# A change to a kernel

A Trainium2 kernel in Tile. Each change is traced through the code before it is run; then its result is given, and at the end why.

## The inputs

From the reference program:

~~~python
D_MODEL = 1024
BATCH = 1
SEQ = 256
DEPTH = 2
GRID_W = 64
CTX_LEN = 256
N_ATT_HEADS = 4
ATT_HEAD_DIM = 64
ATT_V_DIM = 2 * ATT_HEAD_DIM
QK_WIDTH = N_ATT_HEADS * 2 * ATT_HEAD_DIM
ATT_WIDTH = N_ATT_HEADS * ATT_V_DIM
CONV_WIDTH = D_MODEL // 4
CONV_WIDTH_K = 3
FOURIER_WIDTH = D_MODEL // 4
FOURIER_GROUPS = 4
FOURIER_GROUP_DIM = FOURIER_WIDTH // FOURIER_GROUPS
MIX_WIDTH = ATT_WIDTH + CONV_WIDTH + FOURIER_WIDTH
IN_WIDTH = 2 * QK_WIDTH + ATT_WIDTH + 3 * CONV_WIDTH + FOURIER_WIDTH
SPLITS = (QK_WIDTH, 2 * QK_WIDTH, 2 * QK_WIDTH + ATT_WIDTH,
          2 * QK_WIDTH + ATT_WIDTH + CONV_WIDTH,
          2 * QK_WIDTH + ATT_WIDTH + 2 * CONV_WIDTH,
          2 * QK_WIDTH + ATT_WIDTH + 3 * CONV_WIDTH)
D_FF = 4 * D_MODEL
Q_BLOCK = 128
ROPE_BASE = 10000.0
LN_EPS = 1e-5
RMS_EPS = 1e-5
DEEPNORM_ALPHA = (2 * DEPTH) ** 0.25
DEEPNORM_BETA = (8 * DEPTH) ** -0.25
N_A_LAYERS = DEPTH // 2
N_B_LAYERS = DEPTH - N_A_LAYERS
SSM_WIDTH = D_MODEL
def setup_inputs(seed=0):
    out = dict(first_inputs(seed))
    for name, value in second_inputs(seed + 1).items():
        if name != "x":
            out[name + "_2"] = value
    return out
def setup_inputs(seed=0):
    import zlib
    import numpy as np
    out = dict(_drawn_inputs(seed))
    spreads = {}
    factors = {'b_mod': 2.73,
     'diff_lambda': 3.012,
     'subln_w': 8.0,
     'conv_b': 8.0,
     'a_norm_g_2': 8.0,
     'a_mod_b_2': 8.0,
     'a_A_re_2': 8.0,
     'a_b_glu_2': 8.0,
     'kv_norm_g_2': 8.0,
     'kv_mod_b_2': 8.0,
     'k_norm_g_2': 8.0,
     'b_norm_g_2': 8.0,
     'b_mod_b_2': 7.208,
     'q_norm_g_2': 8.0}
    for name, (base, spread) in spreads.items():
        noise = np.random.default_rng([zlib.crc32(name.encode()), seed]).standard_normal(out[name].shape)
        drawn = base * np.exp(spread * noise) if base else spread * noise
        out[name] = jnp.asarray(drawn.astype(out[name].dtype))
    for name, factor in factors.items():
        out[name] = (out[name] * factor).astype(out[name].dtype)
    return out
~~~

## The kernel

This version passes the check below. Parts that the changes do not touch are left out, as marked.

~~~python
import math
from contextlib import ExitStack
import numpy as np
import concourse.bass as bass
import concourse.tile as tile
from concourse import mybir
from concourse._compat import with_exitstack
F32 = mybir.dt.float32
F32R = mybir.dt.float32r
I32 = mybir.dt.int32
AF = mybir.ActivationFunctionType
OP = mybir.AluOpType
AX = mybir.AxisListType
PSUM = bass.MemoryType.PSUM
DRAM = bass.MemoryType.DRAM
D = 1024
KT = D // 128
N = 256
ALPHA = 4.0 ** 0.25
RAW = 5
AHEAD = 3
# ... lines 22 to 28 stand in the diff
    p = np.arange(128)
    d = p % 64
    inv = (1.0 / (np.float32(10000.0) ** (np.arange(0, 32, 2, dtype=np.float32) / np.float32(32)))).astype(np.float32)
    tok = np.arange(256)
    pos = np.where((d < 32)[:, None], (tok // 64)[None], (tok % 64)[None]).astype(np.float32)
    ang = (pos * inv[d % 16][:, None]).astype(np.float32).astype(np.float64)
    sign = np.where(d % 32 < 16, -1.0, 1.0)[:, None]
    c = {"ident": np.eye(128)}
    c["cos"], c["sin"] = np.cos(ang), np.sin(ang) * sign
    j = np.arange(64)
    a = 2 * np.pi * (np.outer(j, j) % 64) / 64
# ... lines 40 to 42 left out
    a = 2 * np.pi * (np.outer(t, t) % 256) / 256
# ... lines 44 to 63 left out
_GROUPS = (("ident", "sel3", "selq"), ("cos", "sin", "cs64"), ("c256", "s256"), ("hd2", "selh", "tri", "mask"))
# ... lines 65 to 75 left out
def program(ctx: ExitStack, tc: tile.TileContext, A, out, taps=None):
    nc = tc.nc
    V, S, G, T, SP = nc.vector, nc.scalar, nc.gpsimd, nc.tensor, nc.sync
    MU, AD, SU = OP.mult, OP.add, OP.subtract
    const = ctx.enter_context(tc.tile_pool(name="const", bufs=1))
# ... lines 81 to 84 left out
    psum = ctx.enter_context(tc.tile_pool(name="psum", bufs=4, space=PSUM))
    ctx.enter_context(tc.manual_schedule())
    def at(shape, name="at"):
        return psum.tile(shape, F32, name=name, tag="ps", bufs=4)
# ... lines 89 to 92 left out
    def small(name, n, bufs=6, dt=F32):
        return tmp.tile([128, 64], dt, name=name, tag="small", bufs=14)[:, :n]
    def slot(name, dt=F32):
        return act.tile([128, 512], dt, name=name, tag="b")
# ... lines 97 to 105 left out
    def tap(name, tiles, n=None, dst=0):
        if taps is None or name not in taps:
# ... lines 108 to 113 left out
    def run(gen):
        for whole in gen:
            if whole is not False or state["fine"]:
                pump()
    def weave(main, *lanes):
        for _ in main:
            pump()
            for f in lanes:
                next(f, None)
        for f in lanes:
            run(f)
# ... lines 125 to 127 left out
        for _ in range(state["rate"]):
# ... lines 129 to 134 left out
    def chain(*gens):
        for g in gens:
            yield from g
# ... lines 138 to 159 left out
    state = dict(loaded=0, freed=0, split=0, rate=1, ahead=0, hi=(S,), fills=0, fine=False)
    def job(key, w2d, r0, cols, order=(0, 1, 2, 3), place=True, rows=False):
# ... lines 162 to 239 left out
    def parts2(t, ps):
        return [(t[:, a * 256:a * 256 + 256], ps[a]) for a in range(2)]
    w_mod = [A["w_mod"][l] for l in range(2)]
    vgroups, pgroups = [], []
    def build_plan():
        w = {nm: [A[nm][l] for l in range(2)] for nm in ("w_in", "w_out", "w_up", "w_down")}
        def fills(n):
            for _ in range(n):
                plan.extend(pgroups[state["fills"]][1])
                state["fills"] += 1
# ... lines 250 to 263 left out
        def mlp(l):
            us = []
            for g in range(4):
                for j in range(4):
                    nm = "up" if j < 2 else "down"
# ... lines 269 to 271 left out
            for i, u in enumerate(us):
# ... lines 273 to 275 left out
                while l == 0 and vg and 36 - len(vg) < (i - 2) * 1.2:
                    plan.append(vg.pop(0))
# ... lines 278 to 283 left out
        for i in range(8):
            mg.append([Unit(w_mod[0], 512 * h, 2048 + 512 * i) for h in range(2)])
# ... lines 286 to 288 left out
        for nm, m, n, bias, cols in mats:
            for i in range(n):
                c = cols if i < 4 else cols[:1]
                g = (vgroups if nm in ("l1", "a") else pgroups)
                g.append((nm, [Unit(m, 512 * h, 512 * i) for h in range(2)], i, bias, c))
# ... lines 294 to 298 left out
        for j in range(2):
            job(("u", j), A["a_w_in_2"][0], 0, j * 512, rows=(j == 0))
            if j == 0:
                fills(NFILL[2])
        for j in range(2):
            job(("z", j), A["a_w_in_2"][0], 0, 1024 + j * 512)
        fills(NFILL[3])
# ... lines 306 to 309 left out
        kv, wb = A["kv_w_2"], A["b_w_in_2"][0]
        for j in range(2):
            job(("fk", j), kv, 0, j * 512, rows=(j == 0))
            if j == 0:
# ... lines 314 to 319 stand in the diff
            job(("bout", j), A["b_w_out_2"][0], 0, j * 512, rows=(j == 0))
    mq, mg = {}, []
    build_plan()
    C = {}
# ... lines 324 to 332 left out
    ident = C["ident"]
# ... lines 334 to 341 left out
    def vec(b, name, ap, eng=G):
# ... lines 343 to 349 left out
    x0 = [[slot("x0") for _ in range(2)] for _ in range(4)]
# ... lines 351 to 357 left out
    for nm in ("a_A_re_2", "a_A_im_2"):
# ... lines 359 to 367 left out
        for nm in ("ln1_g", "ln1_b", "ln2_g", "ln2_b"):
# ... lines 369 to 372 left out
    for nm in ("a_norm_g_2", "a_mod_b_2", "a_b_glu_2", "kv_norm_g_2", "kv_mod_b_2", "b_norm_g_2", "b_mod_b_2"):
        vec(2, nm, rows(A[nm]))
    for nm in ("k_norm_g_2", "q_norm_g_2"):
        b, o = 1, fill[1]
        a = A[nm] if len(A[nm].shape) == 2 else A[nm].rearrange("(o p) -> o p", o=1)
        for h in range(2):
            G.dma_start(vrow[o:o + 1, b, 64 * h:64 * h + 64], a)
        VI[nm] = (b, o, 1)
        fill[b] += 1
    lam_in = slot("lam_in")
    G.dma_start(lam_in, A["diff_lambda"].rearrange("(o l) f d -> o (l f d)", o=1).to_broadcast([128, 512]))
# ... lines 384 to 387 left out
    def transposed(dst, src, rows_):
        w = src.free_size()
        p = at([128, 128], "pT")
        T.transpose(p[:w, :rows_], src, ident[:rows_, :rows_])
        V.tensor_copy(dst, p[:w, :rows_])
# ... lines 393 to 395 left out
    S.activation(ce, cT, AF.Exp, scale=-1.0)
    V.tensor_scalar(ce, ce, 1.0, None, op0=AD)
# ... lines 398 to 404 left out
    def VT(name):
        b, o, n = VI[name]
        return vT[:, b, o:o + n]
    trans_vec(0)
    ldr = t256("ldr", 128)[:32].rearrange("k (g p) -> k g p", g=2)
    V.tensor_copy(ldr, ld.rearrange("k (g o) -> k g o", o=1).to_broadcast([32, 2, 64]))
    trans_vec(3)
    dt = const.tile([128, 32], F32, name="dt")
    transposed(dt, ldr.rearrange("k g p -> k (g p)"), 32)
# ... lines 414 to 420 stand in the diff
        for h, u in enumerate(units):
            raw = raw_of(u)
            for q in range(4):
# ... lines 424 to 429 stand in the diff
        p8 = at([128, 4, 3], "g8")
        for i in range(4):
# ... lines 432 to 444 stand in the diff
            for s in range(2):
                V.tensor_tensor(mods["l0"][s][:, o:o + 4], p8[:, :, s], VT("b_mod0")[:, o:o + 4], op=AD)
        return gemv(mg[i], out_, True)
    def gemv_lanes(groups, lag=4):
# ... lines 449 to 455 left out
        def end(nm, i, bias, accs):
            p = at([128, 4, 2], "g8")
            for s, a in enumerate(accs):
                for q in range(4):
                    T.matmul(p[:, q, s:s + 1], a[:, q * 128:(q + 1) * 128], ones32[:, 0:1], start=True, stop=True)
            for s in range(len(accs)):
                V.tensor_tensor(mods[nm][s][:, 4 * i:4 * i + 4], p[:, :, s], VT(bias)[:, 4 * i:4 * i + 4], op=AD)
            known[nm] = known.get(nm, 0) + 1
        n = 0
        for nm, units, i, bias, cols in groups:
            accs = [slot("ga") for _ in cols]
            for h, u in enumerate(units):
                while u.raw is None or state["freed"] < plan.index(u) - LAG:
                    yield
                for j in range(4):
                    k = 4 * h + j
                    for a, c in zip(accs, cols):
# ... lines 473 to 479 left out
                    n += len(cols)
# ... lines 481 to 497 left out
        V.tensor_scalar(t, v.bitcast(I32), 1, None, op0=OP.logical_shift_right)
# ... lines 499 to 510 left out
        for _ in rsqrt_steps(dst, v, n):
            pass
    XP = [[const.tile([128, 512], F32, name=f"xT{s}{k}") for k in range(KT // 2)] for s in range(2)]
    XT = [[XP[s][k // 2][:, k % 2 * 256:k % 2 * 256 + 256] for k in range(KT)] for s in range(2)]
    COL = (slice(0, 256), slice(256, 512))
    class Stats:
        def __init__(self, s, sums=True):
# ... lines 518 to 545 left out
        def total_ln(self):
            self.p = self.total()
        def small_ln(self):
# ... lines 549 to 561 left out
        def spread_ln(self):
# ... lines 563 to 569 left out
        def small_rms(self):
# ... lines 571 to 575 left out
        def spread_rms(self):
# ... lines 577 to 580 left out
        for m, (hi, lo, src, sc, sh) in zip(ms, parts):
# ... lines 582 to 590 left out
    def mod_split2(hl, src, k, gp, sh):
        m, hi, lo = t512("m2"), hl[0].two(k), hl[1].two(k)
# ... lines 593 to 604 left out
    class Norm:
        def __init__(self, s, st, keep, mod=None, hl=None, cols=None):
# ... lines 607 to 614 left out
        def pair(self, k):
# ... lines 616 to 631 left out
        for _ in inter(*gens):
            pass
    def inter(*gens):
        gens = list(gens)
        while gens:
            for g in list(gens):
                if next(g, DONE) is DONE:
                    gens.remove(g)
                else:
                    yield
# ... lines 642 to 650 left out
        V.scalar_tensor_tensor(t[0], sc, 1.0, g, op0=AD, op1=MU)
        V.scalar_tensor_tensor(t[1], sc, 1.0, b, op0=AD, op1=MU)
        V.tensor_tensor(t[1], t[1], sh, op=AD)
        return t
    def wide_tiles(n=512):
        if n == 512:
            return [slot("mh", F32R) for _ in range(KT)], [slot("ml", F32R) for _ in range(KT)]
        return Tiles("mh", F32R), Tiles("ml", F32R)
    def transpose_x(j):
        for k in range(4 * j, 4 * j + 4):
            p = at([128, 4, 128], "pT")
            for i in range(4):
                T.transpose(p[:, i, :], x0[i][j][:, (k % 4) * 128:(k % 4) * 128 + 128], ident)
            for s in range(2):
                S.copy(XT[s][k].rearrange("p (a b) -> p a b", a=2), p[:, 2 * s:2 * s + 2, :])
    sc1p = pair8("sc1p")
    M0 = wide_tiles()
    def first_mod(q):
        def out_(p8):
            bias = VT("b_mod0")
            for s in range(2):
                m = mods["l0"][s]
                for j in range(2):
                    c = slice(8 * j + 2 * q, 8 * j + 2 * q + 2)
                    V.tensor_tensor(m[:, c], p8[:, 2 * j:2 * j + 2, s], bias[:, c], op=AD)
                V.tensor_scalar(sc1p[s][:, 2 * q:2 * q + 2], m[:, 8 + 2 * q:10 + 2 * q], 1.0, None, op0=AD)
        yield from gemv(mq[q], out_)
        for k in (2 * q, 2 * q + 1):
            mod_split([(M0[0][k][:, COL[s]], M0[1][k][:, COL[s]], XT[s][k], sc1p[s][:, k:k + 1], mods["l0"][s][:, k:k + 1])
                       for s in range(2)], start=True)
        yield
    def attention(l, heads, q, k, v, streams, sink):
        ntok = 2 * len(streams)
        units = [(h, s, i) for h in heads for s in range(len(streams)) for i in range(2)]
        st = {}
        def scores(u):
# ... lines 687 to 703 stand in the diff
            ex, sm = st[u]
            rc = small("rc", 2)
            V.reciprocal(rc, sm)
            V.tensor_tensor(rc[:, 1:2], rc[:, 1:2], nlam[l], op=MU)
            V.tensor_scalar(ex[1], ex[1], rc[:, 1:2], None, op0=MU)
            V.scalar_tensor_tensor(ex[0], ex[0], rc[:, 0:1], ex[1], op0=MU, op1=SU)
        def turn(u):
            e = st[u][0][0]
            kt = e.free_size() // 128
            pt = at([128, kt, 128], "pT")
            for j in range(kt):
                T.transpose(pt[:, j, :], e[:, j * 128:(j + 1) * 128], ident)
            aT = slot("aT").rearrange("p (a b) -> p a b", a=4)[:, :kt, :]
            S.copy(aT, pt)
            st[u] = aT
        def values(u):
            h, s, i = u
            t = 2 * s + i
            if t == 0:
                st[h] = (slot("o").rearrange("p (a b) -> p a b", a=4), small("ss", 4))
            o, ss = st[h]
            aT, t0 = st.pop(u), streams[s][1].start // 128
            kt = aT.shape[1]
            po = at([128, 128], "po")
            for j in range(kt):
                T.matmul(po, aT[:, j, :], v[t0 + j][:, h * 128:(h + 1) * 128], start=(j == 0), stop=(j == kt - 1))
            S.copy(o[:, t, :], po)
            sq = t256("sqo", 128)
            S.activation(sq, po, AF.Square, accum_out=ss[:, t:t + 1])
        def scale(h):
            o, ss = st[h]
            vv, r = small("ov", 4), small("or", 4)
# ... lines 736 to 767 left out
    def layer(l, mh, ml, first, ns):
# ... lines 769 to 812 left out
        hi, lo = {}, {}
# ... lines 814 to 871 left out
        ALL = slice(0, 512)
        streams = [(COL[0], ALL)] + ([(COL[1], COL[1])] if ns == 2 else [])
        att = lambda heads: attention(l, heads, q, k, v, streams, sink)
        uf = gemm(("uf", l), (mxh, mxl, n, ev_to("f", "u")))
        gg = gemm(("gg", l), (mxh, mxl, n, ev_to("gb", "gc")))
        first(l, ev_q, ev_k, ev_v, att, uf, gg, fourier, conv)
        tap(f"mixh{l}", [hi[i] for i in range(8)])
        tap(f"mixl{l}", [lo[i] for i in range(8)])
        def residual(stats, gate, j, tw_=tw):
            def ev(i, ps):
                m = 4 * j + i
                whole = n == 512 and len(tw_) == 2
                for a in range(2):
                    s, r = (tw_[a], m) if whole else (tw_[0], m + a)
                    V.scalar_tensor_tensor(XT[s][r], ps[:, 256 * a:256 * a + 256] if whole else ps[a],
                                           md[s][:, gate * 8 + r:gate * 8 + r + 1],
                                           XT[s][r], op0=MU, op1=AD)
                    if stats is not None and whole:
                        stats[s].add()
                if stats is not None and not whole:
# ... lines 892 to 895 left out
        H = [[hi[i] for i in range(8)], [lo[i] for i in range(8)]]
        stats = [Stats(s) for s in tw]
        run(gemm(("out", l, 0), (*H, n, residual(stats, 2, 0))))
        M2 = wide_tiles(n)
        g1, b1 = VT(f"ln1_g{l}"), VT(f"ln1_b{l}")
        keep = keep_of(g1, b1, ALPHA)
        norms = [Norm(s, stats[s], keep, mod_of(g1, b1, md[s][:, 32:40], md[s][:, 24:32]), M2) for s in tw]
        boundary(("out", l, 1), [(*cut(H, s), 256, residual(stats, 2, 1, (s,))) for s in tw], norms)
        tap(f"ln1_{l}", XT[0])
        tap(f"ln1_{l}", XT[1], dst=256)
# ... lines 906 to 912 stand in the diff
                def ev(i, ps):
                    m = 4 * j + i
                    r = t512("r")
                    for o, p in ((r, ps),) if c.stop - c.start == 512 else parts2(r, ps):
# ... lines 917 to 923 left out
                    else:
# ... lines 925 to 928 left out
                        for o in range(2):
                            a, b = (t[:, c] for t in hh[m + o])
                            S.copy(a, r[:, o * 256:o * 256 + 256])
# ... lines 932 to 937 left out
            for j in range(2):
                key = ("up", l, g, j)
                if g == 0 and j == 0:
                    start(key, [(*cut(M2, s), 256, ev_up(0, COL[s])) for s in tw], norms)
                else:
                    run(gemm(key, (*M2, n, ev_up(j, slice(0, n)))))
            H = [[hh[i][a] for i in range(8)] for a in range(2)]
            run(gemm(("down", l, g, 0), (*H, n, residual(stats if g == 3 else None, 5, 0))))
            if g < 3:
                run(gemm(("down", l, g, 1), (*H, n, residual(None, 5, 1))))
        if l == 0:
            while known.get("l1", 0) < 12:
                pump()
            m1, M3 = mods["l1"], [wide_tiles(N), wide_tiles(N)]
            mod = [mod_of(g2, b2, m1[s][:, 8:16], m1[s][:, 0:8]) for s in tw]
            keeps = [keep_of(g2, b2, ALPHA), None]
            norms = [Norm(s, stats[s], keeps[s], mod[s], M3[s], slice(0, 256)) for s in tw]
# ... lines 955 to 957 left out
        boundary(("down", l, 3, 1), [(*cut(H, s), 256, residual(stats, 5, 1, (s,))) for s in tw], norms)
        return norms, M3
    def boundary(key, passes, norms):
        g = gemm(key, *passes)
# ... lines 962 to 968 stand in the diff
        state["ahead"], state["hi"] = 0, (S,)
        conv = lambda i: split_weights(jobs[key].first + i + 4)
        next(g)
        a.st.total_ln()
        piece(g)
        all_of(a.st.small_ln())
        conv(1)
        next(g)
        a.st.spread_ln()
        piece(g)
        all_of(a.pair(0))
        conv(2)
        piece(g)
        all_of(a.pair(2))
        conv(3)
        piece(g)
        conv(4)
        for _ in g:
# ... lines 987 to 999 stand in the diff
        b.st.total_ln()
        piece(g)
        all_of(b.st.small_ln(), chain(a.pair(4), a.pair(6)))
        piece(g)
        next(g)
        b.st.spread_ln()
        piece(g)
        all_of(b.pair(0))
        piece(g)
        all_of(b.pair(2))
    def start(key, passes, norms):
        g = gemm(key, *passes)
        if len(passes) == 2:
            norm_along(norms, g)
            for k in (4, 6):
                piece(g)
                all_of(norms[1].pair(k))
        else:
            for k in (2, 4, 6, None):
                piece(g)
                if k:
                    all_of(norms[0].pair(k))
        for _ in g:
            pump()
    sM, sO, sT = ([scratch.tile([128, w], F32, name=f"{nm}{i}") for i in range(4)]
                  for nm, w in (("sM", 2048), ("sO", 2048), ("sT", 1536)))
# ... lines 1026 to 1045 left out
        V.scalar_tensor_tensor(o, a, s, b, op0=o1, op1=o2)
# ... lines 1047 to 1062 left out
        V.tensor_tensor(o, p, e.bitcast(F32), op=MU)
# ... lines 1064 to 1069 left out
        V.tensor_tensor(r2, r, r, op=MU)
        ts(p, r2, -1.9515295891e-4, MU, 8.3321608736e-3, AD)
        V.tensor_tensor(p, p, r2, op=MU)
# ... lines 1073 to 1075 left out
        V.tensor_tensor(p, p, r2, op=MU)
# ... lines 1077 to 1079 left out
        for _ in range(2):
# ... lines 1081 to 1083 left out
        V.tensor_tensor(a, s, s, op=MU)
# ... lines 1085 to 1092 left out
        V.tensor_tensor(x, a_re, dt, op=MU)
        exp_(mag, x)
        yield
        V.tensor_tensor(th, a_im, dt, op=MU)
# ... lines 1097 to 1100 left out
        V.tensor_tensor(br, mag, c1, op=MU)
        V.tensor_tensor(bi, mag, s1, op=MU)
        ts(nr, br, -1.0, AD)
        V.tensor_tensor(den, a_re, a_re, op=MU)
        V.tensor_tensor(x, a_im, a_im, op=MU)
        V.tensor_tensor(den, den, x, op=AD)
        V.reciprocal(den, den)
        yield
        V.tensor_tensor(cr, nr, a_re, op=MU)
        V.tensor_tensor(x, bi, a_im, op=MU)
        V.tensor_tensor(cr, cr, x, op=AD)
        V.tensor_tensor(cr, cr, den, op=MU)
        yield
        V.tensor_tensor(ci, bi, a_re, op=MU)
        V.tensor_tensor(x, nr, a_im, op=MU)
        V.tensor_tensor(ci, ci, x, op=SU)
        V.tensor_tensor(ci, ci, den, op=MU)
        r4 = t32(True)
        V.tensor_tensor(r4, mag, mag, op=MU)
        V.tensor_tensor(r4, r4, r4, op=MU)
# ... lines 1121 to 1129 left out
    def over(t, p0, np_, n, lead=None):
# ... lines 1131 to 1161 left out
        V.tensor_tensor(t1, src, over(s5v[re], p0, 4, 16, 2), op=MU)
        V.tensor_tensor(t2, src, over(s5v[im], p0, 4, 16, 2), op=MU)
        V.tensor_tensor(dst[:, 0], t1[:, 0], t2[:, 1], op=SU)
        V.tensor_tensor(dst[:, 1], t1[:, 1], t2[:, 0], op=AD)
    def s5_group(a):
        p0 = 4 * a
        cn = t256("cn").rearrange("p (j d n) -> p j d n", j=2, d=2)
        for j, nm in enumerate(("a_C_re_2", "a_C_im_2")):
# ... lines 1170 to 1173 left out
        for j, nm in enumerate(("a_B_re_2", "a_B_im_2")):
            v = A[nm].rearrange("b (k g) p c -> (b g) p k c", g=2)
            for g in range(2):
                S.dma_start(bn[64 * g:64 * g + 64, j], v[g][:, p0:p0 + 4, :])
        for _ in range(WAIT):
            yield
        CA = slot("CA").rearrange("p (n j k c) -> p n j k c", n=4, j=2, k=4)
        BA = slot("BA").rearrange("p (n j k c) -> p n j k c", n=4, j=2, k=4)
        B0 = t256("B0").rearrange("p (n j k c) -> p n j k c", n=2, j=2, k=4)
        pc = at([128, 2, 128], "pT")
        for j in range(2):
            T.transpose(pc[:, j, :], cn[:, j].rearrange("p d n -> p (d n)"), ident)
        for j in range(2):
            V.tensor_copy(B0[:, 1, j], bn[:, j])
            p5 = pc[:, j, :].rearrange("p (q g c) -> p q g c", q=4, g=2)
            for h in range(2):
                S.copy(CA[64 * h:64 * h + 64, 0, j], p5[64 * h:64 * h + 64, :, h, :])
        yield
        turn_by(B0[:, 0], B0[:, 1], "cr", "ci", p0)
        yield
        for n in range(4):
            turn_by(BA[:, n], BA[:, n - 1] if n else B0[:, 0], "br", "bi", p0)
            if n < 3:
                turn_by(CA[:, n + 1], CA[:, n], "br", "bi", p0)
            yield
        return CA, BA, B0
    def s5_prepare(a, i, mats):
        CA, BA, B0 = mats
        pp = slice(2 * i, 2 * i + 2)
        cz = [slot("cz") for _ in range(2)]
        G.memset(cz[1], 0.0)
        G.memset(cz[0], 0.0)
        yield
        bz = slot("bz")
# ... lines 1208 to 1217 stand in the diff
        for h in range(2):
            l = slice(64 * h, 64 * h + 64)
            for j in range(2):
                for k in range(2):
                    G.tensor_copy(d[l, k, j, :, h, :], BA[l, 3::-1, j, 2 * i + k, :])
# ... lines 1223 to 1227 left out
        s5["ready"].append((a, i, (cz, bz)))
        yield
    def s5_multiply(a, i, ops, tag):
        cz, bz = ops
        b, o = a // 2, 2 * (a % 2) + i
        p0 = 4 * a + 2 * i
        pi = psum.tile([128, 2, 128], F32, name="pi", tag=tag, bufs=4)
        for k in range(2):
            for j in range(2):
                c = k * 256
                T.matmul(pi[:, k, :], cz[j][:, c + 128:c + 256], cz[j][:, c:c + 128], start=(j == 0), stop=(j == 1))
        pm = psum.tile([128, 4, 128], F32, name="pm", tag=tag, bufs=4)
        for k in range(4):
            T.transpose(pm[:, k, :], bz[:, k * 128:(k + 1) * 128], ident)
        ii = t256("ii").rearrange("p (k n) -> p k n", k=2)
        G.memset(ii, 0.0)
        mz = slot("mz")
# ... lines 1245 to 1255 stand in the diff
            SP.dma_start(sM[b][:, o * 512:(o + 1) * 512], mz)
        s5["evac"].append(evac)
        s5["store"].append(store)
    units = [(a, i) for a in range(8) for i in range(2)]
    s5 = dict(left=len(units), cap=2, ready=[], evac=[], store=[])
    def s5_flow():
        for a, i in units:
            if i == 0:
                mats = yield from s5_group(a)
            yield from s5_prepare(a, i, mats)
            while len(s5["ready"]) >= s5["cap"]:
                yield
    def s5_mult(tag="ps"):
        s5_store()
        if s5["ready"]:
            s5_multiply(*s5["ready"].pop(0), tag)
            s5["left"] -= 1
    def s5_evac():
        while s5["evac"]:
            s5["evac"].pop(0)()
    def s5_store():
        while s5["store"] and not s5["evac"]:
            s5["store"].pop(0)()
    def s5_side(gap):
        while s5["left"]:
            if s5["ready"]:
                for _ in range(gap):
# ... lines 1283 to 1290 left out
    def lambdas():
        for l in range(2):
            dots = const.tile([128, 2], F32, name=f"dots{l}")
            for j in range(2):
                o = l * 256 + j * 128
                sc = small("lam_s", 64)
                V.scalar_tensor_tensor(sc, lam_in[:, o:o + 64], 1.0, lam_in[:, o + 64:o + 128], op0=MU, op1=MU,
                                       accum_out=dots[:, j:j + 1])
# ... lines 1299 to 1308 left out
    def first0(l, ev_q, ev_k, ev_v, att, uf, gg, fourier, conv):
# ... lines 1310 to 1329 left out
        constants(1, "cst1", G)
# ... lines 1331 to 1333 left out
        state["rate"] = 4
        run(gv)
# ... lines 1336 to 1339 left out
        run(qk[0])
        for s in range(2):
            for k in range(KT):
                G.tensor_scalar(XT[s][k], XT[s][k], ALPHA, 0.0, op0=MU, op1=AD)
        state["rate"] = 1
# ... lines 1345 to 1347 left out
        L = chain(qk[1], uf, inter(gg, fourier()))
        next(L)
        next(L)
        weave(att(range(4)), L, chain(*(gemv_l0(i) for i in range(6))), L)
        run(inter(conv(), chain(gemv_l0(6), gemv_l0(7))))
    def first1(l, ev_q, ev_k, ev_v, att, uf, gg, fourier, conv):
        both = [Two(M1[0][a], M1[1][a]) for a in range(2)]
# ... lines 1355 to 1357 left out
        for _ in gq:
            pass
        for i in range(8):
            piece(gk)
            if i < 2:
                all_of(norms[1].pair(4 + 2 * i))
        for _ in gk:
            pass
        run(gemm(("v", 1), (*both, 512, ev_v), tok=True))
# ... lines 1367 to 1373 stand in the diff
            self.a, self.b = a, b
        def __getitem__(self, k):
            return Half(self.a[k], self.b[k])
    class Half:
# ... lines 1378 to 1382 left out
    def mlp_side(l):
        if l:
            side.append(s5_turns())
        else:
            side.append(gemv_lanes(vgroups))
    norms, M1 = layer(0, *M0, first0, 2)
    tap("ln2_0", XT[0])
    norms, _ = layer(1, *M1[0], first1, 1)
    X = XT[0]
    st = Stats(0, sums=False)
    for k in range(0, KT, 2):
        if k:
            all_of(norms[0].pair(k))
        st.add(2)
    tap("ln2_1", X)
    constants(3, "cst1", G)
    def rms_pair(st, sets, keep=None):
        def pair(k):
            t = t512("nx") if keep is None else keep.two(k)
            V.tensor_tensor(in2(t), in2(XP[0][k // 2]), over2(st.R[:, 0, :]), op=MU)
# ... lines 1403 to 1405 left out
        return pair
    def gain_of(g, sc):
        t = pair8("gain")[0]
        V.scalar_tensor_tensor(t, sc, 1.0, g, op0=AD, op1=MU)
        return t
# ... lines 1411 to 1441 stand in the diff
            S.activation(o, p, AF.Tanh, scale=0.5)
        for o, p in parts2(t, ps):
            V.scalar_tensor_tensor(o, o, 1.0, p, op0=AD, op1=MU)
    def ev_z(j):
# ... lines 1446 to 1450 left out
        return t.rearrange("p (a b) -> p a b", b=64)
    def table(src, b, n):
        t = [slot("tab") for _ in range(n)]
        for i in range(n):
# ... lines 1455 to 1461 stand in the diff
        for i in range(8):
            c, w = slice(i * 64, (i + 1) * 64), mm_[i // 2][:, i % 2 * 256:]
            T.matmul(vr[:, c], w[:, :128], u[:, c], start=True, stop=True)
            T.matmul(vi[:, c], w[:, 128:256], u[:, c], start=True, stop=True)
        wr, wi, t1, t2 = (slot(nm) for nm in ("wr", "wi", "t1", "t2"))
        V.tensor_tensor(wr, vr, cos, op=MU)
        V.tensor_tensor(t1, vi, sin, op=MU)
        V.tensor_tensor(wr, wr, t1, op=AD)
        V.tensor_tensor(wi, vi, cos, op=MU)
        V.tensor_tensor(t2, vr, sin, op=MU)
        V.tensor_tensor(wi, wi, t2, op=SU)
        V.tensor_tensor_scan(t1, r4, wr, 0.0, op0=MU, op1=AD)
        yield
        V.tensor_tensor_scan(t2, r4, wi, 0.0, op0=MU, op1=AD)
        so, sj = table(sO, b, 4), table(sI, b, 2)
        sr, si, x1 = slot("sr"), slot("si"), slot("x1")
        G.memset(b3(sr)[:, :, 0:1], 0.0)
        G.memset(b3(si)[:, :, 0:1], 0.0)
        V.tensor_tensor(wr, t1, cos, op=MU)
        V.tensor_tensor(wi, t2, sin, op=MU)
        V.tensor_tensor(b3(sr)[:, :, 1:], b3(wr)[:, :, :63], b3(wi)[:, :, :63], op=SU)
        V.tensor_tensor(x1, t1, sin, op=MU)
        V.tensor_tensor(t2, t2, cos, op=MU)
        V.tensor_tensor(b3(si)[:, :, 1:], b3(x1)[:, :, :63], b3(t2)[:, :, :63], op=AD)
        yield
        py = at([128, 512], "py")
        for i in range(8):
            c, w = slice(i * 64, (i + 1) * 64), so[i // 2][:, i % 2 * 256:]
            T.matmul(py[:, c], sj[i // 4][:, i % 4 * 128:i % 4 * 128 + 128], u[:, c], start=True, stop=False)
            T.matmul(py[:, c], w[:, :128], sr[:, c], start=False, stop=False)
            T.matmul(py[:, c], w[:, 128:256], si[:, c], start=False, stop=True)
        y2 = t512("y2")
        S.activation(y2, py, AF.Square)
        V.tensor_scalar(y2, y2, 0.044715, 1.0, op0=MU, op1=AD)
        V.tensor_tensor(y2, y2, py, op=MU)
# ... lines 1497 to 1508 stand in the diff
    gz = [gemm(("z", j), (*AH, N, ev_z(j))) for j in range(2)]
    yh, yl = wide_tiles(N)
    for k in (2, 4, 6, None):
        piece(gu[0])
        if k:
            all_of(rn(k))
    for _ in gu[0]:
# ... lines 1516 to 1522 stand in the diff
    gh, gl = wide_tiles(N)
    def ev_glu(j):
        def ev(i, ps):
            k, t = 4 * j + i, t512("gl")
            for a in range(2):
                c = slice(a * N, a * N + N)
                S.activation(t[:, c], ps[a], AF.Tanh, bias=hb[:, k + a:k + a + 1], scale=0.5)
# ... lines 1530 to 1533 left out
    for j in range(2):
        run(gemm(("glu", j), (yh, yl, N, ev_glu(j))))
    def residual2(st, gate, j):
        def ev(i, ps):
            for a in range(2):
                k = 4 * j + i + a
                V.scalar_tensor_tensor(X[k], ps[a], gate[:, k:k + 1], X[k], op0=MU, op1=AD)
            if st is not None:
                st.add(2)
        return ev
    st = Stats(0, sums=False)
    mk, mb = mods["kv"][0], mods["b"][0]
    gk_, gq_ = gain_of(VT("kv_norm_g_2"), mk[:, 8:16]), gain_of(VT("b_norm_g_2"), mb[:, 8:16])
    gains = {}
    for nm, f in (("k_norm_g_2", 1.0), ("q_norm_g_2", 0.125)):
        gains[nm] = const.tile([128, 1], F32, name=f"gain_{nm}")
        V.tensor_scalar(gains[nm], VT(nm), f, None, op0=MU)
# ... lines 1551 to 1555 left out
    G.dma_start(wf, kv_w[:, 2048:2064].rearrange("(k p) n -> p k n", p=128))
    G.dma_start(fb, A["kv_f_bias_2"].rearrange("(o n) -> o n", o=1).to_broadcast([128, 16]))
    split(wfh, wfl, wf)
    for j in range(2):
        run(gemm(("aout", j), (gh, gl, N, residual2(st, md[:, 16:24], j))))
    tap("xa", X)
# ... lines 1562 to 1568 stand in the diff
        for k in range(0, KT, 2):
            mod_split2(QH, xn.two(k), k, gq_, mb)
            yield
    def forget():
        ls = tmp.tile([128, 2, 16], F32, name="ls", bufs=1)
        la = tmp.tile([128, 2, 16], F32, name="la", bufs=1)
        pf = at([128, 2, 16], "pf")
        for t in range(2):
            c = slice(t * 128, (t + 1) * 128)
# ... lines 1578 to 1583 left out
        V.tensor_tensor(la, la, ls, op=OP.min)
        S.activation(la, la, AF.Exp)
        S.activation(la, la, AF.Ln, bias=1.0)
        V.scalar_tensor_tensor(ls, ls, 0.0, la, op0=OP.min, op1=SU)
# ... lines 1588 to 1590 left out
        pc = at([128, 2, 16], "pc")
# ... lines 1592 to 1597 left out
        pF = at([16, 2, 128], "pT")
        for t in range(2):
            T.transpose(pF[:, t, :], Fc[:, t, :], ident)
# ... lines 1601 to 1604 left out
        Fd = scratch.tile([16, 2, N], F32, name="Fd")
# ... lines 1606 to 1615 left out
    def heads(key, hl, dst, gain):
        j = key[1]
        raws, sqs = [], []
        def ev(i, ps):
            r, s = slot("hr"), slot("hs")
            for (o, p), q in zip(parts2(r, ps), (s[:, :N], s[:, N:])):
                S.copy(o, p)
                S.activation(q, p, AF.Square)
            for a in range(2):
                raws.append(r[:, a * N:a * N + N])
                sqs.append(s[:, a * N:a * N + N])
        def post():
            pr = at([128, N], "pr")
            for i in range(4):
                T.matmul(pr[32 * i:32 * i + 32, :], C["hd2"], sqs[i], start=True, stop=True, tile_position=(0, 32 * i))
            va, r = t256("va"), t256("ro")
            V.tensor_scalar(va, pr, 1.0 / 64, 1e-6, op0=MU, op1=AD)
            rsqrt(r, va, N)
            yield
            for i in range(4):
                pb = at([128, N], "pR")
                T.matmul(pb, C["selh"][:, i * 128:(i + 1) * 128], r, start=True, stop=True)
                for h in range(2):
                    p = slice(64 * h, 64 * h + 64)
                    V.scalar_tensor_tensor(dst[4 * j + i][0:64, h * N:(h + 1) * N], raws[i][p], gain[p], pb[p],
                                           op0=MU, op1=MU)
                yield
        return gemm(key, (*hl, N, ev)), post()
    def ev_v(j):
        def ev(i, ps):
            vv[i, j] = slot("fv")
            S.copy(vv[i, j], ps)
        return ev
    oh, ol = wide_tiles(N)
    ot = [[slot("ot") for _ in range(2)] for _ in range(2)]
    def fox(hs):
        stt = {}
        def scores(h):
            k, a = h // 2, N * (h % 2)
            ps = at([128, 384], "sc")
            T.matmul(ps[:, :128], QA[k][0:66, a:a + 128], KA[k][0:66, a:a + 128], start=True, stop=True)
            T.matmul(ps[:, 128:], QA[k][0:66, a + 128:a + 256], KA[k][0:66, a:a + 256], start=True, stop=True)
# ... lines 1658 to 1665 stand in the diff
            stt[h] = (s, rs)
        def turn(h):
            s, rs = stt[h]
            pt = at([128, 3, 128], "pT")
            for j in range(3):
                T.transpose(pt[:, j, :], s[:, j * 128:(j + 1) * 128], ident)
            pT = slot("pT").rearrange("p (a b) -> p a b", a=4)[:, :3, :]
            S.copy(pT, pt)
            stt[h] = (pT, rs)
        def values(h):
            pT, rs = stt.pop(h)
            j, c = h // 8, (h % 8) * 64
            po = at([128, 2, 64], "po")
# ... lines 1679 to 1692 left out
    def gate(ks):
        for k in ks:
            p = at([128, 2, 128], "pT")
            j, c = k // 4, k % 4 * 128
            for i in range(2):
                T.transpose(p[:, i, :], ot[i][j][:, c:c + 128], ident)
            t = t256("og")
            V.scalar_tensor_tensor(t, p.rearrange("p a b -> p (a b)"), 0.5, zT[k // 2][:, k % 2 * N:k % 2 * N + N],
                                   op0=MU, op1=MU)
            split(oh[k], ol[k], t)
            yield
# ... lines 1704 to 1706 left out
    for k in (2, 4, 6, None):
        piece(gk)
        if k:
            all_of(rn(k))
    for _ in gk:
        pass
    next(qm)
    next(qm)
    weave(gq, chain(qm, pk), forget())
    gv = gemm(("fv", 0), (*KH, N, ev_v(0)), tok=True, nm=2)
    weave(gv, pq)
    gk, pk = heads(("fk", 1), KH, KA, gains["k_norm_g_2"])
    gq, pq = heads(("fq", 1), QH, QA, gains["q_norm_g_2"])
    gv = gemm(("fv", 1), (*KH, N, ev_v(1)), tok=True, nm=2)
    zT = {}
# ... lines 1722 to 1728 stand in the diff
        run(gemm(("bout", j), (oh, ol, N, residual2(None, mb[:, 16:24], j))))
    for k in range(KT):
        p = at([128, 2, 128], "pT")
        for i in range(2):
            T.transpose(p[:, i, :], X[k][:, i * 128:(i + 1) * 128], ident)
# ... lines 1734 to 1736 left out
_INS = ["x", "c", "ctx", "c_ctx", "w_mod", "b_mod", "w_in", "diff_lambda", "subln_w", "conv_w", "conv_b", "w_out",
        "ln1_g", "ln1_b", "w_up", "w_down", "ln2_g", "ln2_b", "c_2", "a_norm_g_2", "a_mod_w_2", "a_mod_b_2",
        "a_w_in_2", "a_log_dt_2", "a_A_re_2", "a_A_im_2", "a_B_re_2", "a_B_im_2", "a_C_re_2", "a_C_im_2", "a_D_2",
        "a_w_glu_2", "a_b_glu_2", "a_w_out_2", "kv_norm_g_2", "kv_mod_w_2", "kv_mod_b_2", "kv_w_2", "kv_f_bias_2",
        "k_norm_g_2", "b_norm_g_2", "b_mod_w_2", "b_mod_b_2", "b_w_in_2", "q_norm_g_2", "b_w_out_2"]
def kernel(**inputs):
    import concourse.bacc as bacc
    from concourse.bass_utils import run_bass_kernel_spmd
# ... lines 1745 to 1754 left out
~~~

## The check

Each version is built for the chip and then run in the instruction-level simulator with its race detector on. The run must end, and the outputs must be finite and agree with the reference within bounds. A version can fail by a data race, a semaphore race, a deadlock, NaN or inf, wrong values, a read of memory that it has not written, or a refusal by the build. The simulator fills memory that was never written with NaN and refuses most reads of bytes that still belong to an earlier tile. Tile gives a tile its slot at its first write; tiles of one tag take their slots in the order in which the code first writes them, while other ready work may be reordered; a deadlock over slots is found when the kernel is built.

## Change 1, to the kernel above

~~~diff
--- before.py
+++ after.py
@@ -22,7 +22,7 @@
 LAG = 2
 WAIT = 4
 NSLOT = 42
-NFILL = (3, 1, 2, 2, 2)
+NFILL = (3, 1, 3, 1, 1)
 NEG = -1.0e30
 SWAP = [(i + 16) % 32 for i in range(32)]
 def _constants():
@@ -314,6 +314,7 @@
                 fills(NFILL[4])
             job(("fq", j), wb, 0, j * 512)
             job(("fv", j), kv, 0, 1024 + j * 512, rows=True)
+        fills(len(pgroups) - state["fills"])
         for j in range(2):
             job(("fz", j), wb, 0, 1024 + j * 512)
         for j in range(2):
@@ -414,7 +415,7 @@
     mods = {}
     for nm, n, s in (("l0", 48, 2), ("l1", 48, 2), ("a", 24, 1), ("kv", 16, 1), ("b", 24, 1)):
         mods[nm] = [const.tile([128, n], F32, name=f"mod_{nm}{i}") for i in range(s)]
-    def gemv(units, out_, wait=False):
+    def gemv(units, out_, wait=False, halves=False):
         while wait and any(u.raw is None for u in units):
             yield
         ps = at([128, 512], "gv")
@@ -424,6 +425,8 @@
                 T.matmul(ps[32 * q:32 * q + 32, :], cs1[:, 4 * h + q, :], raw[:, q, :], start=(h == 0), stop=(h == 1),
                          tile_position=(0, 32 * q))
             done_with(u)
+            if halves and h == 0:
+                yield
         g = t512("gsb")
         S.copy(g, ps)
         yield
@@ -432,13 +435,16 @@
             T.matmul(p8[:, i, :], g[:, i * 128:(i + 1) * 128], C["sel3"], start=True, stop=True)
         out_(p8)
         yield
-    def filler():
-        if pgroups:
-            nm, units, i, bias, cols = pgroups.pop(0)
-            o = 4 * i
+    def fillers():
+        for nm, units, i, bias, cols in pgroups:
             def out_(p8):
-                V.tensor_tensor(mods[nm][0][:, o:o + 4], p8[:, :, 2], VT(bias)[:, o:o + 4], op=AD)
-            yield from gemv(units, out_)
+                V.tensor_tensor(mods[nm][0][:, 4 * i:4 * i + 4], p8[:, :, 2], VT(bias)[:, 4 * i:4 * i + 4], op=AD)
+            yield from gemv(units, out_, halves=True)
+    rest = fillers()
+    def fill_in(n):
+        for _ in range(n):
+            next(rest, None)
+            yield
     def gemv_l0(i):
         def out_(p8):
             o = 16 + 4 * i
@@ -687,17 +693,18 @@
             h, s, i = u
             qc, kc = streams[s]
             nk = kc.stop - kc.start
-            mx, sm, ex = small("mx", 2), small("sm", 2), []
-            ps = []
+            sm, ex, mx, ps = small("sm", 2), [], [], []
             for p in range(2):
                 r = slice(64 * p, 64 * p + 64)
                 c = slice(qc.start + i * 128, qc.start + i * 128 + 128)
                 ps.append(at([128, nk], "sc"))
                 T.matmul(ps[p], q[h][r, c], k[h][r, kc], start=True, stop=True)
             for p in range(2):
-                V.tensor_reduce(mx[:, p:p + 1], ps[p], axis=AX.X, op=OP.max, negate=True)
+                mx.append(small("mx", 1))
+                V.tensor_reduce(mx[p], ps[p], axis=AX.X, op=OP.max, negate=True)
+            for p in range(2):
                 e = slot("e")[:, :nk]
-                S.activation(e, ps[p], AF.Exp, bias=mx[:, p:p + 1], scale=1.0, accum_out=sm[:, p:p + 1])
+                S.activation(e, ps[p], AF.Exp, bias=mx[p], scale=1.0, accum_out=sm[:, p:p + 1])
                 ex.append(e)
             st[u] = (ex, sm)
         def combine(u):
@@ -906,7 +913,7 @@
         stats = [Stats(s) for s in tw]
         g2, b2 = VT(f"ln2_g{l}"), VT(f"ln2_b{l}")
         mlp_side(l)
-        state["hi"] = (S, G)
+        state["hi"] = (S,) if l else (S, G)
         for g in range(4):
             hh = {}
             def ev_up(j, c):
@@ -962,7 +969,7 @@
         a = norms[0]
         if len(passes) == 1:
             run(g)
-            idle(a.st.total_ln, a.st.small_ln, a.st.spread_ln, a.pair, NFILL[1] if key[0] == "out" else 1)
+            idle(a.st.total_ln, a.st.small_ln, a.st.spread_ln, a.pair, (1, 1, 1))
             return
         for _ in range(4):
             piece(g)
@@ -987,13 +994,13 @@
             pass
         state["ahead"] = AHEAD
     def idle(total, small_, spread, pair, n):
-        f = chain(*(filler() for _ in range(n)))
-        next(f, None)
+        run(fill_in(n[0]))
         total()
         all_of(small_())
-        run(f)
+        run(fill_in(n[1]))
         spread()
         all_of(pair(0))
+        run(fill_in(n[2]))
     def norm_along(norms, g):
         a, b = norms
         next(g)
@@ -1208,10 +1215,15 @@
         d0, d1 = (t.rearrange("p (k n g c) -> p k n g c", k=2, g=2, c=16) for t in cz)
         for h in range(2):
             l = slice(64 * h, 64 * h + 64)
-            S.mul(d1[l, :, 0:4, h, :], CA[l, :, 1, pp, :].rearrange("p n k c -> p k n c"), -1.0)
-            G.tensor_copy(d0[l, :, 0:4, h, :], CA[l, :, 0, pp, :].rearrange("p n k c -> p k n c"))
             for j, d in enumerate((d0, d1)):
-                S.copy(d[l, :, 4:8, h, :], B0[l, 0, j, pp, :].rearrange("p k (o c) -> p k o c", o=1).to_broadcast([64, 2, 4, 16]))
+                s = CA[l, :, j, pp, :].rearrange("p n k c -> p k n c")
+                o = B0[l, 0, j, pp, :].rearrange("p k (o c) -> p k o c", o=1).to_broadcast([64, 2, 4, 16])
+                if j:
+                    S.mul(d[l, :, 0:4, h, :], s, -1.0)
+                    S.copy(d[l, :, 4:8, h, :], o)
+                else:
+                    G.tensor_copy(d[l, :, 0:4, h, :], s)
+                    G.tensor_copy(d[l, :, 4:8, h, :], o)
         G.memset(bz, 0.0)
         yield
         d = bz.rearrange("p (k r t g c) -> p k r t g c", k=2, r=2, t=4, g=2)
@@ -1245,11 +1257,9 @@
         def evac():
             for t in range(4):
                 r = slice(32 * t, 32 * t + 32)
-                for k in range(2):
-                    V.scalar_tensor_tensor(ii[r, k, 32 * t:32 * t + 32], ident[r, r], VT("a_D_2")[r, p0 + k:p0 + k + 1],
-                                           pi[r, k, :32], op0=MU, op1=AD)
-                if t < 3:
-                    S.copy(ii[r, :, 32 * t + 32:], pi[r, :, 32:128 - 32 * t])
+                S.copy(ii[r, :, 32 * t:], pi[r, :, :128 - 32 * t])
+            for k in range(2):
+                V.scalar_tensor_tensor(ii[:, k, :], ident, VT("a_D_2")[:, p0 + k:p0 + k + 1], ii[:, k, :], op0=MU, op1=AD)
             S.copy(mz, pm.rearrange("p a b -> p (a b)"))
         def store():
             SP.dma_start(sI[b][:, o * 256:(o + 1) * 256], ii.rearrange("p k n -> p (k n)"))
@@ -1367,7 +1377,7 @@
         side.extend((flow, s5_side(2)))
         state["fine"] = True
         L = chain(uf, inter(gg, fourier()))
-        weave(att(range(4)), L, chain(*(filler() for _ in range(NFILL[0]))), L)
+        weave(att(range(4)), L, fill_in(9), L)
         run(conv())
     class Two:
         def __init__(self, a, b):
@@ -1411,31 +1421,16 @@
     md = mods["a"][0]
     AH = wide_tiles(N)
     rn = rms_pair(st, [(gain_of(VT("a_norm_g_2"), md[:, 8:16]), md[:, 0:8], AH)])
-    idle(st.total_ln, st.small_rms, st.spread_rms, rn, 1)
+    idle(st.total_ln, st.small_rms, st.spread_rms, rn, (2, 1, 1))
     while side:
         pump()
-    movers = (V, S, G)
-    turn_ = [0]
-    def move(dst, src, scale=None, engines=movers):
-        e = engines[turn_[0] % len(engines)]
-        turn_[0] += 1
-        if scale is not None:
-            (S.mul(dst, src, scale) if e is S else e.tensor_scalar(dst, src, scale, None, op0=MU))
-        else:
-            (S.copy if e is S else e.tensor_copy)(dst, src)
     U = {}
     zT, yT = {}, {}
     def ev_u(j):
         def ev(i, ps):
-            b = 2 * j + i // 2
-            U[b], t_ = slot("U"), slot("u")
-            u4 = U[b].rearrange("p (a q j) -> p a q j", a=2, q=4)
-            for o, p in parts2(t_, ps):
+            t = U[2 * j + i // 2] = slot("u")
+            for o, p in parts2(t, ps):
                 S.copy(o, p)
-            for a in range(2):
-                for q in range(4):
-                    for t in range(4):
-                        move(u4[32 * t:32 * t + 32, a, q, :], t_[32 * q:32 * q + 32, a * N + t:a * N + N:4])
         return ev
     def silu2(t, ps):
         for o, p in parts2(t, ps):
@@ -1455,7 +1450,15 @@
             SP.dma_start(t[i], src[b][:, i * 512:(i + 1) * 512])
         return t
     def ssm(b):
-        u = U[b]
+        pu = at([128, 512], "pu")
+        p4, u4 = (t.rearrange(f, a=2, q=4) for t, f in ((pu, "p (a q j) -> p a q j"), (U[b], "p (a j q) -> p a q j")))
+        for q in range(4):
+            for t in range(4):
+                r, s = slice(32 * q, 32 * q + 32), slice(32 * t, 32 * t + 32)
+                T.matmul(p4[s, :, q, :], ident[r, r], u4[r, :, t, :], start=True, stop=True,
+                         tile_position=(32 * q, 32 * t))
+        u = slot("U")
+        S.copy(u, pu)
         mm_, (cos, sin, r4) = table(sM, b, 4), table(sT, b, 3)
         yield
         vr, vi = at([128, 512], "vr"), at([128, 512], "vi")
@@ -1497,12 +1500,16 @@
         S.activation(y2, y2, AF.Tanh, scale=math.sqrt(2 / math.pi))
         V.scalar_tensor_tensor(y2, y2, 1.0, py, op0=AD, op1=MU)
         yield
-        y4 = y2.rearrange("p (a q j) -> p a q j", a=2, q=4)
+        py = at([128, 512], "pu")
+        p4, y4 = (t.rearrange("p (a q j) -> p a q j", a=2, q=4) for t in (py, y2))
+        for q in range(4):
+            for t in range(4):
+                r, s = slice(32 * q, 32 * q + 32), slice(32 * t, 32 * t + 32)
+                T.matmul(p4[r, :, t, :], ident[s, s], y4[s, :, q, :], start=True, stop=True,
+                         tile_position=(32 * t, 32 * q))
         y = yT[b] = slot("y")
         for a in range(2):
-            for q in range(4):
-                for t in range(4):
-                    move(y[32 * q:32 * q + 32, a * N + t:a * N + N:4], y4[32 * t:32 * t + 32, a, q, :], 0.5)
+            S.mul(y[:, a * N:a * N + N].rearrange("p (j t) -> p t j", t=4), p4[:, a], 0.5)
         split(yh.two(2 * b), yl.two(2 * b), y)
         yield
     gu = [gemm(("u", j), (*AH, N, ev_u(j))) for j in range(2)]
@@ -1516,7 +1523,7 @@
         pass
     L = chain(gu[1], gz[0])
     weave(inter(ssm(0), ssm(1)), L, L)
-    weave(inter(ssm(2), ssm(3)), gz[1], chain(*(filler() for _ in range(NFILL[3]))))
+    weave(inter(ssm(2), ssm(3)), gz[1], fill_in(5))
     tap("sg", [yT[i] for i in range(4)])
     hb = const.tile([128, KT], F32, name="half_b")
     V.tensor_scalar(hb, VT("a_b_glu_2"), 0.5, None, op0=MU)
@@ -1562,7 +1569,7 @@
     KH, QH = wide_tiles(N), wide_tiles(N)
     xn = Tiles("xn")
     rn = rms_pair(st, [(gk_, mk[:, 0:8], KH)], xn)
-    idle(st.total_ln, st.small_rms, st.spread_rms, rn, NFILL[4])
+    idle(st.total_ln, st.small_rms, st.spread_rms, rn, (1, 1, 1))
     KA, QA = ([slot(nm) for _ in range(KT)] for nm in ("KA", "QA"))
     vv = {}
     def q_mod():
@@ -1658,8 +1665,10 @@
             s = slot("s")[:, :384]
             V.tensor_tensor(s, ps, C["mask"], op=AD)
             mx, sm = small("mx", 2), small("sm", 2)
-            for i, c in ((0, slice(0, 128)), (1, slice(128, 384))):
+            cs = slice(0, 128), slice(128, 384)
+            for i, c in enumerate(cs):
                 V.tensor_reduce(mx[:, i:i + 1], s[:, c], axis=AX.X, op=OP.max, negate=True)
+            for i, c in enumerate(cs):
                 S.activation(s[:, c], s[:, c], AF.Exp, bias=mx[:, i:i + 1], accum_out=sm[:, i:i + 1])
             rs = small("rs", 2)
             V.reciprocal(rs, sm)
@@ -1722,7 +1731,7 @@
     gz = [gemm(("fz", j), (*QH, N, ev_z(j))) for j in range(2)]
     L = chain(gk, inter(gq, pk), inter(gv, pq))
     weave(fox(range(8)), L, L)
-    L = chain(gz[0], inter(gz[1], gate(range(4))))
+    L = chain(gz[0], inter(gz[1], gate(range(4)), fill_in(9)))
     weave(fox(range(8, 16)), L, L)
     run(gate(range(4, 8)))
     for j in range(2):
~~~

### Trace

1. The diff in order.
   - `NFILL` becomes (3,1,3,1,1), and the plan gains `fills(len(pgroups) - state["fills"])` after the `fq`/`fv` jobs.
   - `gemv` gains `halves`, a yield after h=0 that leaves its "gv" bank (tag "ps", 4 slots) open.
   - `filler` becomes one generator `rest`, stepped by `fill_in(n)`.
   - Attention `scores`: one `mx` tile per p, tag "small" (14).
   - `state["hi"]` is `(S,)` for l=1; `idle` takes a triple.
   - `s5_prepare`: d0 on G, d1 on S.
   - `evac`: four S copies, then a full-width add of D on V.
   - `first1` uses `fill_in(9)`.
   - `ev_u` and `ssm` replace partition moves by 32x32 identity matmuls into new "pu" PSUM tiles.
   - `fox` loop is split; the remaining hunks pass new `fill_in` counts.

2. Filler counts. `mods` gives kv 16 and b 24 columns, four per group, so 4+6 = 10 groups in `pgroups`. Each `gemv(..., halves=True)` yields three times: after h=0, after `S.copy(g, ps)`, after `out_`. That is 30 steps. Consumption: 9 in `first1`, 3 at the "out" boundary, 3 at the "down" boundary, 2+1+1 in the a idle, 5 in the second ssm weave, 3 in the kv idle, 9 offered at the end: 9, 12, 15, 19, 24, 27, 30 reached. The plan holds 3, 4, 7, 8, 9, then 10 groups. The a idle reaches step 19, the first half of group 7, which is planned. Counts agree.

3. Does `out_` bind late? It reads `nm`, `i`, `bias` from `fillers`, but `yield from gemv` calls it before the loop advances. `mods["kv"]` needs 4 groups, 12 steps, reached at the "out" boundary. `mods["b"]` shift and scale are its first 16 columns, so groups 5 to 8, 24 steps, done before `gain_of(VT("b_norm_g_2"), mb[:, 8:16])`. The gate columns 16:24 need all 10 groups; step 30 emits `out_` on the way, inside the last `fill_in(9)`, before "bout". Each consumer follows its writer.

4. Does the open "gv" bank exhaust tag "ps"? After step 19 gv stays live through the first ssm weave. There, `pu` is read by `S.copy(u, pu)` at once; `vr` and `vi` are written and last read before the next yield; `py` likewise. Live at most gv + vr + vi = 3 of 4. In an idle: gv, the total's `p`, later R and `g8`. How gemm's accumulators are tagged is in lines left out, but boundaries run pieces beside "ps" tiles in the base. No cycle shows on the printed lines. Lines for raw-ring gating are left out as well.

5. Attention: `mx.append(small("mx", 1))` is written by the reduce and read by the `Exp` bias of the same p; both `sc` tiles are read inside the call. One more "small" tile per unit, released at once, against 14. In `fox` the two column ranges 0:128 and 128:384 are disjoint, and the exp of each still follows its own reduce. Both close.

6. `s5_prepare`: j=0 sends `CA[l,:,0,pp,:]` to d0 rows 0:4 and B0 to 4:8 on G; j=1 sends -CA and B0 to d1 on S. Same destinations and signs as removed. CA, B0 and cz are SBUF, so G may touch them. Equal values.

7. `evac`, t=0: `ii[0:32,:,0:128] <- pi[0:32,:,0:128]`; t=1: `ii[32:64,:,32:128] <- pi[..., :96]`; t=3: `ii[96:128,:,96:128] <- pi[..., :32]`. The old split gave columns 32t:32t+32 from `:32` and the rest from `32:128-32t`: identical. D times `ident` then lands on the diagonal only; the lower blocks keep the memset zero. `ii` is in SBUF and the PSUM reader is S. Closed.

8. Indices of the new transposition. `u4` is "p (a j q) -> p a q j", so `u4[r,:,t,:]` with q=1, t=2 reads rows 32:64, columns a*256 + 4j + 2. It lands in `p4[64:96,:,1,:]`, columns a*256+64+j. The removed move put `t_[32q.., a*N+t::4]` at `u4[32t.., a, q]`: the same. Back: `p4[r,:,t,:]` holds token 4j+t of row block q, and `S.mul` writes "p (j t) -> p t j" with 0.5. Same values. Each start clears only bits of bank x quadrant, and no group accumulates, so the data of earlier matmuls stays.

9. Who orders these 16 writes? `tile_position=(32 * q, 32 * t)`: instruction 1 is row tile 0, column tile 0, writing `pu` partitions 0:32, columns of q=0. Instruction 5 is row tile 32, column tile 0, writing partitions 0:32 of the same bank, columns of q=1. `pu` is [128,512] fp32 = 2048 bytes, exactly one bank, so all sixteen share it. Every quadrant gets a write from each of four row tiles, 128 columns each. Every q reads a different partition range with a different weight tile.

10. Can instructions 1 and 5 overlap? The Trainium skill's TensorE page says matmuls on different tiles run concurrently, starting about 4 ns apart and finishing in order; 128 columns take over 50 ns, so four instructions on, the first is still writing. Its PSUM page says different row tiles may not write one bank at the same time and software must order them: two such writes in one bank x quadrant were measured to raise the collision error at four or more fp32 columns. Does Tile put a wait between? Same-bank TensorE pairs get only queue order, and row tiles are the named exception where that is not enough. Nothing in `ssm` separates them: no read of `pu` stands between q=0 and q=1.

11. The second block repeats it: q fixed, t inner gives row tiles 0, 32, 64, 96 in sequence, all with column tile 32q, directly adjacent into one quadrant of `py`. Here consecutive instructions, not ones four apart, clash. The base's printed tilings, `tile_position=(0, 32 * q)` and `(0, 32 * i)`, keep one row tile per bank, and attention scores at rows 0 and 64 use separate "sc" tiles. So this pattern is new among the printed lines.

12. Weighing. Filler counts, slot use, the D add, the G copies and the index maps close. What stays open is the unordered row-tile writes into one PSUM bank, met first at `ssm(0)` in the `pu` block and more sharply in the second block. Values would otherwise be right, so the forecast is a PSUM bank conflict among accesses that nothing orders; the remaining doubt is whether the detector treats two TensorE row tiles as concurrent.

Verdict before the run: it fails with a data race (chance of passing: 45 in 100).

### Result

The version failed with a data race.

~~~text
PsumBankConflict: PSUM bank conflict (core 0): PE WRITE(pu_11609) and the earlier PE WRITE(pu_11609) both use PSUM bank 3, partitions 0-31, and nothing orders them: the earlier instruction is PE instruction #5963 and engine PE is only synchronized with PE instructions through #5950. PSUM collision: two Tensor Engine matmuls from different row tiles (stationary operands at SBUF partitions 0 and 32, tiling mode 32x32) write the same PSUM bank quadrant (partitions 0-31 and 0-31) without ordering. The PE array runs different row tiles of one tiling mode concurrently; on trn2 this is NRT error 1004 (PSUM_COLLISION) at 4 or more fp32 columns per matmul and silently wrong sums at 1-2 columns.
Prior Instruction I-11610 :  PE Matmult wait:S[Activation_49]>=914 out=[dt.float32@pu_11609_set:[[512, 32], [256, 2], [1, 64]]] in=[dt.float32@u_11591_set:[[512, 32], [4, 128]], dt.float32@cst0_78_set:[[643, 32], [1, 32]]] start_tensor_calc=True stop_tensor_calc=True tile_size=(32, 32) tile_position=(0, 0) 
Current Instruction I-11614 :  PE Matmult out=[dt.float32@pu_11609_set+64:[[512, 32], [256, 2], [1, 64]]] in=[dt.float32@u_11591_set+16384:[[512, 32], [4, 128]], dt.float32@cst0_78_set+20608:[[643, 32], [1, 32]]] start_tensor_calc=True stop_tensor_calc=True tile_size=(32, 32) tile_position=(32, 0) 
~~~

## Trying a fix

Steps 9 to 11 found this: instructions I-11610 and I-11614 write `pu_11609` in bank 3, partitions 0-31, from row tiles 0 and 32, unordered. The repair can be an order between the row tiles or, as here, one row tile per bank; the second block has the same slip and is mended too.

~~~diff
--- before.py
+++ after.py
@@ -1456,6 +1456,6 @@
             for t in range(4):
                 r, s = slice(32 * q, 32 * q + 32), slice(32 * t, 32 * t + 32)
-                T.matmul(p4[s, :, q, :], ident[r, r], u4[r, :, t, :], start=True, stop=True,
-                         tile_position=(32 * q, 32 * t))
+                T.matmul(p4[s, :, q, :], ident[:, r], u4[:, :, t, :], start=True, stop=True,
+                         tile_position=(0, 32 * t))
         u = slot("U")
         S.copy(u, pu)
@@ -1506,6 +1506,6 @@
             for t in range(4):
                 r, s = slice(32 * q, 32 * q + 32), slice(32 * t, 32 * t + 32)
-                T.matmul(p4[r, :, t, :], ident[s, s], y4[s, :, q, :], start=True, stop=True,
-                         tile_position=(32 * t, 32 * q))
+                T.matmul(p4[r, :, t, :], ident[:, s], y4[:, :, q, :], start=True, stop=True,
+                         tile_position=(0, 32 * q))
         y = yT[b] = slot("y")
         for a in range(2):
~~~

Contracting all 128 partitions against 32 columns of `ident` selects the same 32 rows, the other products being zero for finite data, so all writes use the one full-height row tile, as `gemv` does with `cs1`. No PSUM tile is added, which matters while a half-done "gv" holds a slot. The remaining risk is a later fault that this stop hid, in raw-ring gating or the remaining filler counts; the printed counts make that less likely. Chance of passing: 80 in 100.

The patched version passed the check.

The run passed with both blocks patched, so the fault is cured: all sixteen matmuls of a block now span all row groups, and nothing is added to order them. One row tile per bank was not the only repair open, as said before the run: an order between the row tiles would have met the rule as well. The patch gives up the overlap of row tiles; column tiles may still overlap. The second block's original form was never reached by a run, and the patched version was not run on a chip. No other printed place needs the mend.

## Why change 1 failed

The deciding rule is in the Trainium skill's PSUM page: different row tiles may not write one bank and quadrant at once, and software must order them. Before the change these moves were copies by V, S and G in SBUF, so TensorE wrote no PSUM for them. On a chip the original writes would do harm: each has 128 columns, and that page reports error 1004 from four up.

The trace in hindsight. The forecast of failure was right. Steps 9 and 10 decided it and hold: they name the pair that the message names and find no read of `pu` between the two.

The result settles the doubt in step 12: the detector does treat row tiles as concurrent. Step 11's clash in the second block was not reached in the failing run. Step 4 rested partly on left-out gemm lines; the patched version's pass shows that the slots did not run into a deadlock, not that its count of three is exact. The other hunks of change 1 stand unaltered in the patched version, though no run tested any of them alone.

To carry over. When matmuls use different row tiles, set by the partitions where their operands start, list for each PSUM bank and quadrant the row tiles that write it. Two different row tiles of one tiling mode there need an order between them, which TensorE queue order does not give.
